# A change to a kernel

A Trainium2 kernel in raw Bass. Each change is traced through the code before it is run; then its result is given, and at the end why.

## The inputs

From the reference program:

~~~python
D_MODEL = 1024
BATCH = 1
SEQ = 512
DEPTH = 1
LRU_WIDTH = D_MODEL // 2
LRU_HEADS = 8
LRU_HEAD_DIM = LRU_WIDTH // LRU_HEADS
CONV_WIDTH = 4
LRU_C = 8.0
POOL_WIDTH = D_MODEL // 2
POOL_WINDOWS = (2, 4, 8, 16)
POOL_GROUPS = len(POOL_WINDOWS)
POOL_GROUP_DIM = POOL_WIDTH // POOL_GROUPS
MIX_WIDTH = LRU_WIDTH + POOL_WIDTH
IN_WIDTH = 2 * LRU_WIDTH + POOL_WIDTH
N_EXPERTS = 32
TOP_K = 4
D_EXPERT = D_MODEL
SWIGLU_LIMIT = 7.0
SWIGLU_ALPHA = 1.702
EXPERT_BLOCK = 256
NORM_EPS = 1e-6
kernel_name = "hybrid_rglru_pool_moe_adaln"
_drawn_inputs = setup_inputs
def setup_inputs(seed: int = 0) -> dict:
    key = jax.random.key(seed)
    ks = jax.random.split(key, 28)
    f32 = jnp.float32
    nrm = lambda k, shape, s: jax.random.normal(k, shape, f32) * s
    gain = lambda k: 1.0 + 0.05 * jax.random.normal(k, (DEPTH, D_MODEL), f32)
    u = jax.random.uniform(ks[13], (DEPTH, LRU_WIDTH), f32, minval=0.9, maxval=0.999)
    p = u ** (1.0 / LRU_C)
    lru_lambda = jnp.log(p) - jnp.log1p(-p)
    return {
        "x": nrm(ks[0], (BATCH, SEQ, D_MODEL), 1.0),
        "c": nrm(ks[1], (BATCH, D_MODEL), 1.0),
        "w_ada": nrm(ks[2], (DEPTH, D_MODEL, 6 * D_MODEL), D_MODEL ** -0.5),
        "b_ada": nrm(ks[3], (DEPTH, 6 * D_MODEL), 0.02),
        "norm_mix_pre": gain(ks[4]),
        "norm_mix_post": gain(ks[5]),
        "w_in": nrm(ks[6], (DEPTH, D_MODEL, IN_WIDTH), D_MODEL ** -0.5),
        "conv_w": nrm(ks[7], (DEPTH, CONV_WIDTH, LRU_WIDTH), CONV_WIDTH ** -0.5),
        "conv_b": nrm(ks[8], (DEPTH, LRU_WIDTH), 0.02),
        "gate_a_w": nrm(ks[9], (DEPTH, LRU_HEADS, LRU_HEAD_DIM, LRU_HEAD_DIM), LRU_HEAD_DIM ** -0.5),
        "gate_a_b": nrm(ks[10], (DEPTH, LRU_WIDTH), 0.02),
        "gate_x_w": nrm(ks[11], (DEPTH, LRU_HEADS, LRU_HEAD_DIM, LRU_HEAD_DIM), LRU_HEAD_DIM ** -0.5),
        "gate_x_b": nrm(ks[12], (DEPTH, LRU_WIDTH), 0.02),
        "lru_lambda": lru_lambda,
        "pool_w": nrm(ks[14], (DEPTH, POOL_GROUPS, POOL_GROUP_DIM, POOL_GROUP_DIM), POOL_GROUP_DIM ** -0.5),
        "pool_b": nrm(ks[15], (DEPTH, POOL_WIDTH), 0.02),
        "pool_scale": 1.0 + 0.05 * jax.random.normal(ks[16], (DEPTH, POOL_WIDTH), f32),
        "w_out": nrm(ks[17], (DEPTH, MIX_WIDTH, D_MODEL), MIX_WIDTH ** -0.5),
        "norm_ffn_pre": gain(ks[18]),
        "norm_ffn_post": gain(ks[19]),
        "router_w": nrm(ks[20], (DEPTH, D_MODEL, N_EXPERTS), D_MODEL ** -0.5),
        "router_b": nrm(ks[21], (DEPTH, N_EXPERTS), 0.01),
        "expert_w1": nrm(ks[22], (DEPTH, N_EXPERTS, D_MODEL, 2 * D_EXPERT), D_MODEL ** -0.5),
        "expert_b1": nrm(ks[23], (DEPTH, N_EXPERTS, 2 * D_EXPERT), 0.02),
        "expert_w2": nrm(ks[24], (DEPTH, N_EXPERTS, D_EXPERT, D_MODEL), D_EXPERT ** -0.5),
        "expert_b2": nrm(ks[25], (DEPTH, N_EXPERTS, D_MODEL), 0.02),
    }
def setup_inputs(seed=0):
    import zlib
    import numpy as np
    out = dict(_drawn_inputs(seed))
    spreads = {}
    factors = {'gate_a_b': 5.559,
     'gate_x_b': 4.89,
     'pool_b': 3.29,
     'router_b': 3.249,
     'expert_b1': 5.988,
     'expert_b2': 8.0}
    for name, (base, spread) in spreads.items():
        noise = np.random.default_rng([zlib.crc32(name.encode()), seed]).standard_normal(out[name].shape)
        drawn = base * np.exp(spread * noise) if base else spread * noise
        out[name] = __import__('jax').numpy.asarray(drawn.astype(out[name].dtype))
    for name, factor in factors.items():
        out[name] = (out[name] * factor).astype(out[name].dtype)
    return out
~~~

## The kernel

This version passes the check below. Parts that the changes do not touch are left out, as marked.

~~~python
import concourse.bass as bass
from concourse import mybir
from contextlib import ExitStack
def hybrid_layer(nc, x, c, w_ada, b_ada, norm_mix_pre, norm_mix_post, w_in, conv_w, conv_b, gate_a_w, gate_a_b,
                 gate_x_w, gate_x_b, lru_lambda, pool_w, pool_b, pool_scale, w_out, norm_ffn_pre, norm_ffn_post,
                 router_w, router_b, expert_w1, expert_b1, expert_w2, expert_b2, out):
    fp32, i32, u32 = mybir.dt.float32, mybir.dt.int32, mybir.dt.uint32
    ALU, ACT, AX = mybir.AluOpType, mybir.ActivationFunctionType, mybir.AxisListType
    P = 128
    T, D = x.shape[1], x.shape[2]
    TT = T // P
    KT = D // P
    E, F2 = expert_w1.shape[1], expert_w1.shape[3]
    F = F2 // 2
    TOPK = 4
    FT = w_in.shape[2] // P // 3
    CONV = conv_w.shape[1]
    LRU_C, EPS, LIMIT, ALPHA = 8.0, 1e-6, 7.0, 1.702
    J = 4
    H = 32
    QW = D // J
    QM = QW // P
    UW = F2 // J
    N2 = 2
    HW = D // N2
    YP = N2 * H
    STEPS_MAX = T * TOPK // (2 * H) + E
    NQ = 2 * STEPS_MAX + 4
    EMPTY = 1 << 20
    PADC, PADP = CONV - 1, 15
    VECS = 72
    h_rows = nc.dram_tensor("h_rows", (T * J, QW), fp32).ap()
    y_rows = nc.dram_tensor("y_rows", (T * TOPK * N2, HW), fp32).ap()
    x1_rows = nc.dram_tensor("x1_rows", (T, D), fp32).ap()
    h_store = h_rows.rearrange("(t j) c -> t (j c)", j=J)
# ... lines 36 to 40 left out
    w2_v = expert_w2[0].rearrange("e (c p r) n -> e p c (r n)", p=P, r=2)
    ctx = ExitStack()
    with ctx:
        def sb(name, shape, dt=fp32):
            return ctx.enter_context(nc.sbuf_tensor(name, shape, dt))
        def sem(name):
            return ctx.enter_context(nc.semaphore(name))
        def sems(name, n):
            return [sem(f"{name}{i}") for i in range(n)]
        W1 = sb("W1", [P, 2, KT, F2])
        W2 = sb("W2", [P, J, 2, D])
        OV = sb("OV", [P, 6656])
# ... lines 53 to 56 left out
        G = sb("G", [P, TT, E])
        ident = sb("ident", [P, P])
        ones = sb("ones", [P, P])
# ... lines 60 to 62 left out
        stat = sb("stat", [P, 8, TT])
        def carver(area):
            at = [0]
            def take(*shape):
                n = 1
                for size in shape:
                    n *= size
                v = area[:, at[0]:at[0] + n]
                at[0] += n
                assert at[0] <= area.shape[1], (at[0], area.shape)
                if len(shape) > 1:
                    names = "abcd"[:len(shape)]
                    v = v.rearrange(f"p ({' '.join(names)}) -> p {' '.join(names)}", **dict(zip(names, shape)))
                return v
            return take
        def flat(v):
            return v.rearrange("p a b -> p (a b)")
# ... lines 80 to 82 left out
        HALF = KT // 2
        A_lo, A_hi = flat(W1[:, 0, 0:HALF, :]), flat(W1[:, 0, HALF:KT, :])
        B_lo, B_hi = flat(W1[:, 1, 0:HALF, :]), flat(W1[:, 1, HALF:KT, :])
        ADA_RING, AK = 3, 2
        take = carver(A_lo)
# ... lines 88 to 95 left out
        take = carver(A_hi)
# ... lines 97 to 106 left out
        take = carver(B_lo)
# ... lines 108 to 111 left out
        take = carver(B_hi)
# ... lines 113 to 118 left out
        B_HI = B_hi.shape[1]
# ... lines 120 to 122 left out
        TK = TT * TOPK
        take = carver(B_hi)
# ... lines 125 to 130 left out
        take = carver(OV[:, KT * T:])
        ada_rows = take(3, HW)
        gain_rows = take(2, HW)
        take = carver(OV[:, KT * T:])
        iota_q = take(NQ)
        iota_t = take(P)
        iota_e = take(E)
# ... lines 138 to 145 left out
        exp_f = take(4, E)
        exp_i = take(3, E).bitcast(i32)
# ... lines 148 to 151 left out
        idx_f = take(2, NQ)
        idx_e = take(NQ)
        idx_n = take(NQ).bitcast(i32)
        take = carver(OV)
        xg = [take(QW), take(QW)]
        xT = take(2, QM, P)
        u_sb = take(2, UW)
# ... lines 159 to 161 left out
        sel_e = take(2, P)
        b1_cur = take(UW)
        y_part = [take(HW)[0:YP], take(HW)[0:YP]]
        take = carver(OV[:, 5888:])
        same_j = take(P)
        hot_row = take(E + 1)
        idx = take(2, NQ // 2, 2).bitcast(i32)
        counts = OV[0:1, 6656 - 4 * E:6656].rearrange("p (a e) -> p a e", a=4).bitcast(i32)
        y_all = carver(flat(W1[:, 1, :, :]))(TT, TOPK, D)
        take = carver(flat(W1[:, 0, :, :]))
        x1_back = take(TT, D)
# ... lines 173 to 176 left out
        G_T = take(TT, P)
        bank = [ctx.enter_context(nc.psum_tensor(f"bank{i}", [P, 512], fp32)) for i in range(8)]
        R = 4
# ... lines 180 to 235 left out
        route_const = sem("route_const")
# ... lines 237 to 240 left out
        counts_ok = sem("counts_ok")
# ... lines 242 to 249 left out
        dve_chain = sem("dve_chain")
        act_chain = sem("act_chain")
        pool_chain = sem("pool_chain")
        w1_in = [sems(f"w1_in{s}_", KT) for s in range(2)]
        w2_in = sems("w2_in", J)
        b1_in = sem("b1_in")
        bias_const = sem("bias_const")
        sel_e_ok = sem("sel_e_ok")
        b1_ps = sem("b1_ps")
        b1_ok = sem("b1_ok")
# ... lines 260 to 297 left out
        COL = {name: CONV * FT + n * FT for n, name in enumerate(
# ... lines 299 to 304 left out
        GELU = 2.0 * (2.0 / 3.141592653589793) ** 0.5
        def u_parts(hf):
            return u_sb[:, hf, :].rearrange("p (n two) -> p n two", two=2)
        def col(name, f):
            return cols[:, COL[name] + f:COL[name] + f + 1]
        def flat3(v):
            return v.rearrange("p a b c -> p (a b c)")
        block = ctx.enter_context(nc.Block())
        def apart(engine):
            engine.sem_inc(apart_n, 1)
        def linker(engine, chain):
            n = [0]
            def link(instruction):
                n[0] += 1
                instruction.then_inc(chain, 1)
                engine.wait_ge(chain, n[0])
            return link
        def load_w1(sp, e, slot, k):
            sp.dma_start(W1[:, slot, k, :], w1_v[bass.ds(e, 1), :, k, :].rearrange("e p n -> p (e n)"))\
                .then_inc(w1_in[slot][k], 16)
        def load_w2(engine, e, c, experts=w2_v):
            engine.dma_start(W2[:, c, :, :].rearrange("p r n -> p (r n)"),
                             experts[bass.ds(e, 1), :, c, :].rearrange("e p n -> p (e n)")).then_inc(w2_in[c], 16)
        @block.sync
        def _(sp):
            for i in range(TT):
                sp.dma_start(x1[:, i, :], x[0, i * P:(i + 1) * P, :]).then_inc(x_in[i], 16)
            def load_ada(n):
                v, kk = n // (KT // AK), n % (KT // AK)
                if n >= ADA_RING:
                    sp.wait_ge(ada_used, n - ADA_RING + 1)
                sp.dma_start(ada_ring[:, n % ADA_RING, :, :],
                             w_ada_v[:, kk * AK:(kk + 1) * AK, v * D:(v + 1) * D]).then_inc(ada_in[n % ADA_RING], 16)
            def load_win(part, slot):
                sp.dma_start(win_ring[:, slot, :, :], w_in_v[:, :, part * FT * P:(part + 1) * FT * P])\
                    .then_inc(win_in[slot], 16)
            PIECES = KT // AK
# ... lines 342 to 364 left out
            sp.wait_ge(evac, number["logits", TT - 1] + 1)
            sp.wait_ge(counts_ok, 4)
            for k in range(KT):
                sp.sem_inc(w1_in[1][k], 16)
            load = sp.value_load(counts[0:1, 3, 1:2], min_val=0, max_val=16)
            with sp.If(load > 0):
                for k in range(HALF):
                    load_w1(sp, 1, 1, k)
            sp.wait_ge(idx_ok, 1)
            with sp.If(load > 0):
                for k in range(HALF, KT):
                    load_w1(sp, 1, 1, k)
            step, landed = sp.alloc_register("sp_step"), [sp.alloc_register(f"sp_landed{v}") for v in range(2)]
            sp.reg_mov(step, 0)
            full = sp.alloc_register("sp_full")
            sp.reg_mov(full, 0)
            sp.reg_mov(landed[0], 16)
            sp.reg_mov(landed[1], 16)
            sp.reg_add(landed[1], landed[1], load)
            def add_steps(e):
                n_steps = sp.value_load(counts[0:1, 0, e], min_val=0, max_val=T // (2 * H))
                sp.reg_add(step, step, n_steps)
                n_full = sp.value_load(counts[0:1, 2, e], min_val=0, max_val=T // (2 * H))
                sp.reg_add(full, full, n_full)
            def all_up(s, f):
                sp.wait_ge(u_ps[0], s + 1)
                apart(sp)
                sp.wait_ge(u_ps[1], f + 1)
                apart(sp)
            with sp.Fori(1, E // 2) as pair:
                for slot in range(2):
                    e = 2 * pair + slot
                    add_steps(bass.ds(e - 2, 1))
                    load = sp.value_load(counts[0:1, 3, bass.ds(e, 1)], min_val=0, max_val=16)
                    with sp.If(load > 0):
                        s = sp.snap(step, min_val=0, max_val=STEPS_MAX)
                        f = sp.snap(full, min_val=0, max_val=STEPS_MAX)
                        value = sp.snap(landed[slot], min_val=16, max_val=16 * E)
                        sp.reg_add(landed[slot], landed[slot], 16)
                        for k in range(KT):
# ... lines 405 to 408 left out
                                apart(sp)
                            else:
                                all_up(s, f)
                            load_w1(sp, e, slot, k)
                    sp.nop()
            add_steps(slice(E - 2, E - 1))
            all_up(sp.snap(step, min_val=0, max_val=STEPS_MAX), sp.snap(full, min_val=0, max_val=STEPS_MAX))
# ... lines 416 to 427 left out
        def _(pool):
            link = linker(pool, pool_chain)
            link(nc.gpsimd.memset(ident[:, :], 0.0))
            nc.gpsimd.affine_select(out=ident[:, :], in_=ident[:, :], compare_op=ALU.not_equal, fill=1.0, base=0,
                                    pattern=[[-1, P]], channel_multiplier=1).then_inc(ident_ok, 1)
            nc.gpsimd.memset(ones[:, :], 1.0).then_inc(ident_ok, 1)
            pool.wait_ge(ident_ok, 1)
            by_group = ident[:, :].rearrange("p (g t) -> p g t", t=H)
# ... lines 436 to 455 left out
            pool.dma_start(router_sb, router_w[0].rearrange("(k p) e -> p k e", p=P)).then_inc(router_in, 16)
            pool.dma_start(router_bias, router_b[0:1, :].to_broadcast([P, E])).then_inc(router_in, 16)
            nc.gpsimd.memset(xb_pad[:, :, 0:PADP], 0.0).then_inc(pads_ok, 1)
            nc.gpsimd.iota(inv_count, [[1, PADP + 1]], base=1, channel_multiplier=0,
                           allow_small_or_imprecise_dtypes=True).then_inc(window_ok, 1)
            pool.wait_ge(pool_const, 1)
            L = T + PADP
            for g in range(FT):
# ... lines 464 to 473 left out
                link(nc.gpsimd.tensor_tensor(p_out[:, 0:w - 1], cur[:, PADP:PADP + w - 1], inv_count[:, 0:w - 1], ALU.mult))
                nc.gpsimd.tensor_tensor(p_out, p_out, xb, ALU.subtract).then_inc(pool_ok, 1)
                pool.wait_ge(pool_ok, g + 1)
            pool.wait_ge(bc_ps, 3)
            IMP = dict(allow_small_or_imprecise_dtypes=True)
            nc.gpsimd.iota(iota_q, [[1, NQ]], base=0, channel_multiplier=0, **IMP).then_inc(route_const, 1)
            nc.gpsimd.iota(iota_t, [[0, J], [1, H]], base=0, channel_multiplier=0, **IMP).then_inc(route_const, 1)
            nc.gpsimd.iota(iota_e, [[1, E]], base=0, channel_multiplier=0, **IMP).then_inc(route_const, 1)
            nc.gpsimd.iota(tok_no, [[P * TOPK, TT], [1, TOPK]], base=1, channel_multiplier=TOPK, **IMP)\
                .then_inc(route_const, 1)
            nc.gpsimd.iota(same_j.bitcast(i32), [[-1, J], [0, H]], base=P, channel_multiplier=1).then_inc(bias_const, 1)
            nc.gpsimd.iota(hot_row.bitcast(i32), [[-J, E + 1]], base=P, channel_multiplier=1).then_inc(bias_const, 1)
            link(nc.gpsimd.memset(upper, 1.0))
            nc.gpsimd.affine_select(out=upper, in_=upper, compare_op=ALU.is_gt, fill=0.0, base=0,
                                    pattern=[[1, P]], channel_multiplier=-1).then_inc(route_const, 1)
            for i in range(TT):
                pool.wait_ge(hn_ok, i + 1)
# ... lines 491 to 497 left out
            for hf in range(2):
                nc.gpsimd.memset(y_sb[hf], 0.0).then_inc(y_ok[hf], 1)
            for s in range(2):
                pool.wait_ge(h_stored[s], 16 * TT // 2)
            pool.wait_ge(idx_ok, 1)
            def gather(step):
                nc.gpsimd.tensor_copy(src_cur[:, :].rearrange("p (a b) -> p a b", a=1), idx[:, 0, bass.ds(step, 1), :])\
                    .then_inc(src_ok, 1)
                pool.wait_ge(src_ok, step + 1)
                apart(pool)
                for hf in range(2):
                    pool.indirect_dma_start(xg[hf], None, h_rows, bass.IndirectOffsetOnAxis(ap=src_cur[:, hf:hf + 1], axis=0),
                                            bounds_check=T * J - 1, oob_is_err=False).then_inc(xg_in, 16)
            def scatter(hf, n, step):
                pool.wait_ge(y_ok[hf], n + 1)
                nc.gpsimd.tensor_copy(dst_cur[hf][:, :].rearrange("p (a b) -> p a b", a=1),
                                      idx[0:YP, 1, bass.ds(step, 1), hf:hf + 1]).then_inc(dst_ok[hf], 1)
                pool.wait_ge(dst_ok[hf], n + 1)
                apart(pool)
                pool.indirect_dma_start(y_rows, bass.IndirectOffsetOnAxis(ap=dst_cur[hf][:, 0:1], axis=0), y_sb[hf], None,
                                        bounds_check=T * TOPK * N2 - 1, oob_is_err=False).then_inc(y_stored[hf], 16)
            NOTHING = NQ // 2 - 1
# ... lines 520 to 529 left out
            def scatter_next(hf):
                at = pool.snap(out_step, min_val=0, max_val=NOTHING)
                n = at if hf == 0 else pool.snap(out_full, min_val=0, max_val=STEPS_MAX)
                scatter(hf, n + 1, at)
# ... lines 534 to 574 left out
        def _(act):
# ... lines 576 to 593 left out
            def root(v):
                roots[0] += 1
                act.wait_ge(ms_ok, roots[0])
                nc.scalar.activation(v, v, ACT.Sqrt).then_inc(rms_ok, 1)
# ... lines 598 to 601 left out
            def take_out(what):
                n = number[what]
                act.wait_ge(prod, n + 1)
                return bank[n % R]
# ... lines 606 to 661 left out
            def x1_square(i):
                act.wait_ge(x1_ok, i + 1)
                nc.scalar.activation(junk, x1[:, i, :], ACT.Square, accum_out=stat[:, 5, i:i + 1]).then_inc(x1_sq, 1)
                act.wait_ge(x1_sq, i + 1)
                root(stat[:, 6, i:i + 1])
# ... lines 667 to 690 left out
            def take_xT(hf):
                nc.scalar.activation(flat(xT[:, hf, :, :]), bank[2][:, hf * QW:hf * QW + QW], ACT.Copy).then_inc(xT_ok[hf], 1)
            def sigmoid(hf, n):
                act.wait_ge(glu_ok[hf], n + 1)
                nc.scalar.activation(sig[:, hf, :], u_parts(hf)[:, :, 0], ACT.Sigmoid, scale=ALPHA).then_inc(sig_ok[hf], 1)
            def take_gT(hf, n, free):
                act.wait_ge(gT_ps[hf], n + 1)
                act.wait_ge(y_ps[hf], free + 1)
                nc.scalar.activation(flat(gT[:, hf, :, :]), gT_bank[hf][:, 0:QW], ACT.Copy).then_inc(gT_ok[hf], 1)
            act.wait_ge(xT_ps, 1)
            for hf in range(2):
                take_xT(hf)
            act.wait_ge(counts_ok, 4)
            step, full = act.alloc_register("act_step"), act.alloc_register("act_full")
            turned = act.alloc_register("act_turned")
# ... lines 706 to 709 left out
            def turn_first(free_step):
                take_gT(0, act.snap(turned, min_val=0, max_val=4 * STEPS_MAX), free_step)
                act.reg_add(turned, turned, 1)
            def expert(e):
                n_halves = act.value_load(counts[0:1, 1, e], min_val=0, max_val=T // H)
                n_full = act.value_load(counts[0:1, 2, e], min_val=0, max_val=T // (2 * H))
                with act.If(n_halves > 0):
                    act.wait_ge(b1_ps, act.snap(biased, min_val=0, max_val=E) + 1)
                    nc.scalar.activation(b1_cur, b1_bank[:, :], ACT.Copy).then_inc(b1_ok, 1)
                    act.reg_add(biased, biased, 1)
                    with act.If(n_full > 0):
                        with act.Fori(0, n_full):
                            s = act.snap(step, min_val=0, max_val=STEPS_MAX)
                            f = act.snap(full, min_val=0, max_val=STEPS_MAX)
                            d = act.snap(down_step, min_val=0, max_val=STEPS_MAX)
                            sigmoid(0, s)
                            act.wait_ge(xT_ps, s + 2)
                            take_xT(0)
                            turn_first(d)
                            sigmoid(1, f)
                            act.wait_ge(u_ps[1], f + 2)
                            take_xT(1)
                            act.reg_add(full, full, 1)
                            act.reg_add(step, step, 1)
                    with act.If((n_halves & 1) > 0):
                        s = act.snap(step, min_val=0, max_val=STEPS_MAX)
                        d = act.snap(down_step, min_val=0, max_val=STEPS_MAX)
                        sigmoid(0, s)
                        act.wait_ge(xT_ps, s + 2)
                        for hf in range(2):
                            take_xT(hf)
                        turn_first(d)
                        act.reg_add(step, step, 1)
                    with act.If(n_full > 0):
                        with act.Fori(0, n_full):
                            d = act.snap(down_step, min_val=0, max_val=STEPS_MAX)
                            f = act.snap(down_full, min_val=0, max_val=STEPS_MAX)
                            take_gT(1, f, f)
                            turn_first(d + 1)
                            act.reg_add(down_full, down_full, 1)
                            act.reg_add(down_step, down_step, 1)
                    with act.If((n_halves & 1) > 0):
                        act.reg_add(down_step, down_step, 1)
                act.nop()
            landed = act.alloc_register("act_landed")
            act.reg_mov(landed, 16)
            with act.Fori(0, E - 1) as e:
                expert(bass.ds(e, 1))
                load = act.value_load(counts[0:1, 3, bass.ds(e + 1, 1)], min_val=0, max_val=16)
                with act.If(load > 0):
                    d = act.snap(down_step, min_val=0, max_val=STEPS_MAX)
                    f = act.snap(down_full, min_val=0, max_val=STEPS_MAX)
                    value = act.snap(landed, min_val=16, max_val=16 * E)
                    for part in range(J):
                        if part < J - 1:
                            act.wait_ge(w2_used, (J - 1) * d + (part + 1))
                            apart(act)
                        else:
# ... lines 768 to 770 left out
                            apart(act)
                        act.wait_ge(w2_in[part], value)
                        apart(act)
                        load_w2(act, e, part, w2_v[1:E])
                    act.reg_add(landed, landed, 16)
                act.nop()
            expert(slice(E - 1, E))
# ... lines 778 to 788 left out
        def _(dve):
            link = linker(dve, dve_chain)
            TS, STT, TTo = nc.vector.tensor_scalar, nc.vector.scalar_tensor_tensor, nc.vector.tensor_tensor
            nc.vector.memset(OV[:, KT * T:], 0.0).then_inc(rows_zero, 1)
            nc.vector.memset(gate_f_row[:, :], 0.0).then_inc(rows_zero, 1)
            nc.vector.memset(b1_all[:, :], 0.0).then_inc(rows_zero, 1)
            link(nc.vector.memset(xa_pad[:, :, 0:PADC], 0.0))
            rms_n = [0]
            def rstd(dst, src, link=link):
                rms_n[0] += 1
                TS(dst, src, 1.0 / D, EPS, ALU.mult, ALU.add).then_inc(ms_ok, 1)
                dve.wait_ge(rms_ok, rms_n[0])
                link(nc.vector.reciprocal(dst, dst))
# ... lines 802 to 804 left out
            lam = cols[:, COL["lru_lambda"]:COL["lru_lambda"] + FT]
            STT(lru_c[:, 0, :], lam, -1.0, lam, ALU.mult, ALU.max).then_inc(lam_abs_ok, 1)
            dve.wait_ge(c_sig_ok, 1)
            link(TTo(c_sig, c_sig, c_col, ALU.mult))
            nc.vector.tensor_copy(c_rep, c_sig.unsqueeze(2).to_broadcast([P, KT, H])).then_inc(c_ok, 1)
            for i in range(TT):
                dve.wait_ge(x_sq, i + 1)
# ... lines 812 to 832 left out
            def mod_raw(v):
                dve.wait_ge(ada_used, (v + 1) * (KT // AK))
                nc.vector.tensor_copy(conv_x[:, v, :], bank[6 + v % 2][:, :]).then_inc(mod_row, 1)
# ... lines 836 to 853 left out
            def by_half(v):
                return v.rearrange("p v (n m) -> p v n m", n=N2)
# ... lines 856 to 860 left out
            for f in range(FT):
                dve.wait_ge(evac, number["xa", f] + 1)
                y = conv_x[:, f, :]
                for k in range(CONV):
# ... lines 865 to 870 left out
                    else:
                        STT(y, src, w, y, ALU.mult, ALU.add).then_inc(conv_ok, 1)
                if f % 2:
                    mod_vector(2 + f // 2)
# ... lines 875 to 877 left out
            def gelu_end(f):
                dve.wait_ge(gel_sig, f + 1)
                link(TTo(gel, gel, ga[:, f % 2, :], ALU.mult))
                TTo(catT[:, f, :], catT[:, f, :], gel, ALU.mult).then_inc(gel_ok, 1)
            for f in range(FT):
                dve.wait_ge(lru_in, 3 * f + 3)
                th, b = tanh_m[:, f % 2, :], igate[:, f % 2, :]
                STT(th, decay2[:, f % 2, :], 1.0, th, ALU.add, ALU.mult).then_inc(m2_ok, 1)
                link(TTo(b, b, conv_x[:, f, :], ALU.mult))
                dve.wait_ge(root_ok, f + 1)
# ... lines 888 to 898 left out
                link(TS(gel, gel, 0.044715, 1.0, ALU.mult, ALU.add))
                TTo(gel, gel, g, ALU.mult).then_inc(gel_in, 1)
            gelu_end(FT - 1)
            def over(v, axis, *shape):
                return v.unsqueeze(axis).to_broadcast(list(shape))
            def route_tile(i):
                dve.wait_ge(evac, number["logits", i] + 1)
                if i == 0:
                    dve.wait_ge(router_in, 32)
                    dve.wait_ge(route_const, 5)
                link(TTo(logits[:, i, :], logits[:, i, :], router_bias, ALU.add))
                link(nc.vector.max(top[:, i, :], logits[:, i, :]))
                link(nc.vector.max_index(top_i[:, i, :], top[:, i, :], logits[:, i, :]))
# ... lines 912 to 916 left out
            for i in range(TT):
# ... lines 918 to 923 left out
                link(STT(m, m, stat[:, 4, i:i + 1], bc[:, 0, :], ALU.mult, ALU.mult))
                TTo(x1[:, i, :], x1[:, i, :], m, ALU.add).then_inc(x1_ok, 1)
                dve.wait_ge(x1_ok, i + 1)
                dve.wait_ge(x1_sq, i + 1)
# ... lines 928 to 932 left out
                link(STT(h, x1[:, i, :], stat[:, 6, i:i + 1], bc[:, 2, :], ALU.mult, ALU.mult))
                TTo(h, h, bc[:, 1, :], ALU.add).then_inc(hn_ok, 1)
                if i >= 2:
                    route_tile(i - 2)
# ... lines 937 to 940 left out
            route_tile(TT - 1)
            TTo(top_d, top[:, :, 0:TOPK], top[:, :, 0:1].to_broadcast([P, TT, TOPK]), ALU.subtract).then_inc(top_ok, 1)
            dve.wait_ge(rank_ok, 1)
            link(TS(exp_i[:, 0, :], bank[5][:, 0:E], float(H - 1), None, ALU.add))
            link(TS(exp_i[:, 1, :], exp_i[:, 0, :], 5, None, ALU.arith_shift_right))
            link(TS(exp_i[:, 0, :], exp_i[:, 1, :], 1, None, ALU.add))
            link(TS(exp_i[:, 2, :], exp_i[:, 0, :], 1, None, ALU.arith_shift_right))
            link(nc.vector.tensor_copy(exp_f[:, 0, :], exp_i[:, 2, :]))
            link(nc.vector.tensor_tensor_scan(exp_f[:, 1, :], ones[:, 0:E], exp_f[:, 0, :], 0.0, ALU.mult, ALU.add))
            link(TTo(exp_f[:, 2, :], exp_f[:, 1, :], exp_f[:, 0, :], ALU.subtract))
            link(TS(exp_f[:, 3, :], exp_f[:, 2, :], float(2 * H), None, ALU.mult))
            link(TTo(slot_e[:, 0:TT - 1, :], bank[4][:, 0:(TT - 1) * E].rearrange("p (i e) -> p i e", e=E),
                     over(exp_f[:, 3, :], 1, P, TT - 1, E), ALU.add))
            dve.wait_ge(rank_ok, 2)
# ... lines 955 to 958 left out
            link(TS(tk_i[:, 1, :], tk_i[:, 0, :], 5, None, ALU.arith_shift_right))
            link(TS(tk_i[:, 2, :], tk_i[:, 0, :], H - 1, None, ALU.bitwise_and))
            link(nc.vector.tensor_copy(tk_f[:, 2:4, :], tk_i[:, 1:3, :]))
            for n in range(TK):
                TS(hot_t[:, n, :], iota_t, tk_f[:, 3, n:n + 1], None, ALU.is_equal).then_inc(slots_ok, 1)
                TS(slot_val[:, n, :], iota_q, tk_f[:, 2, n:n + 1], tok_no[:, n:n + 1], ALU.is_equal, ALU.mult)\
                    .then_inc(slots_ok, 1)
            link(TS(exp_i[:, 0, :], exp_i[:, 1, :], 1, None, ALU.arith_shift_right))
            nc.vector.tensor_copy(counts[0:1, 0, :], exp_i[0:1, 2, :]).then_inc(counts_ok, 1)
            nc.vector.tensor_copy(counts[0:1, 1, :], exp_i[0:1, 1, :]).then_inc(counts_ok, 1)
            nc.vector.tensor_copy(counts[0:1, 2, :], exp_i[0:1, 0, :]).then_inc(counts_ok, 1)
            link(TS(exp_f[:, 0, :], exp_i[:, 2, :], 1.0, 16.0, ALU.min, ALU.mult))
            link(nc.vector.memset(exp_f[:, 0, 0:1], 16.0))
            link(nc.vector.tensor_copy(counts[0:1, 3, :], exp_f[0:1, 0, :]))
            dve.sem_inc(counts_ok, 1)
            dve.wait_ge(top_exp, 1)
            link(nc.vector.reduce_sum(top_d[:, :, 0], top_e, axis=AX.X))
            link(nc.vector.reciprocal(top_d[:, :, 1], top_d[:, :, 0]))
# ... lines 977 to 992 left out
            link(TS(idx_f[:, 0, :], idx_n, j_off[:, 0:1], None, ALU.add))
            TTo(idx.rearrange("p v s h -> p v (s h)"), idx_f, over(idx_e, 1, P, 2, NQ), ALU.add).then_inc(idx_ok, 1)
            dve.wait_ge(idx_ok, 1)
            def activate(hf, n, k):
# ... lines 997 to 999 left out
                dve.wait_ge(u_ps[hf], n + 2)
                TTo(u_sb[:, hf, :], bank[hf][:, :], b1_cur, ALU.add).then_inc(u_ok[hf], 1)
                dve.wait_ge(u_ok[hf], n + 2)
                TS(gate, gate, LIMIT, None, ALU.min).then_inc(glu_ok[hf], 1)
                TS(lin, lin, LIMIT, -LIMIT, ALU.min, ALU.max).then_inc(lin_ok[hf], 1)
                dve.wait_ge(lin_ok[hf], n + 1)
                STT(lin, lin, 1.0, gate, ALU.add, ALU.mult).then_inc(mul_ok[hf], 1)
                dve.wait_ge(mul_ok[hf], n + 1)
                dve.wait_ge(sig_ok[hf], n + 1)
                TTo(act_store[:, bass.ds(k, 1), :], lin.unsqueeze(1), sig[:, hf:hf + 1, :], ALU.mult).then_inc(act_ok, 1)
            def finish(hf, n):
                dve.wait_ge(y_ps[hf], n + 2)
                nc.vector.tensor_copy(y_part[hf], bank[4 + hf][YP:2 * YP, :]).then_inc(y_part_ok, 1)
                dve.reg_add(parts, parts, 1)
                dve.wait_ge(y_part_ok, dve.snap(parts, min_val=1, max_val=2 * STEPS_MAX))
                dve.wait_ge(y_stored[hf], 16 * n + 16)
                TTo(y_sb[hf], bank[4 + hf][0:YP, :], y_part[hf], ALU.add).then_inc(y_ok[hf], 1)
            def select(e, slot):
                TS(sel_e[:, slot, :], same_j, hot_row[:, e], None, ALU.mult).then_inc(sel_e_ok, 1)
            select(slice(0, 1), 0)
            dve.wait_ge(x1_stored, 16 * TT)
            dve.wait_ge(counts_ok, 4)
            step, full = dve.alloc_register("dve_step"), dve.alloc_register("dve_full")
            down_step, down_full = dve.alloc_register("dve_down_step"), dve.alloc_register("dve_down_full")
            parts = dve.alloc_register("dve_parts")
# ... lines 1025 to 1027 left out
            with dve.Fori(0, E // 2) as pair:
                for slot in range(2):
                    e = 2 * pair + slot
                    n_halves = dve.value_load(counts[0:1, 1, bass.ds(e, 1)], min_val=0, max_val=T // H)
                    n_full = dve.value_load(counts[0:1, 2, bass.ds(e, 1)], min_val=0, max_val=T // (2 * H))
                    dve.wait_ge(sel_e_ok, dve.snap(e + 1, min_val=1, max_val=E))
                    select(bass.ds(e + 1, 1), 1 - slot)
                    with dve.If(n_halves > 0):
# ... lines 1036 to 1083 left out
        def _(pe):
# ... lines 1085 to 1088 left out
            def ready(what):
                n = number[what]
                if n >= R:
                    pe.wait_ge(evac, n - R + 1)
                return bank[n % R]
            def mod_piece(n):
                v, kk = n // (KT // AK), n % (KT // AK)
                if v >= 2 and kk == 0:
                    pe.wait_ge(mod_row, v - 1)
                pe.wait_ge(ada_in[n % ADA_RING], 16 * (n // ADA_RING + 1))
                for k in range(AK):
                    for half in range(N2):
                        g = N2 * k + half
                        last = mm(bank[6 + v % 2][H * g:H * g + H, :], c_rep[:, kk * AK + k, :],
                                  ada_ring[:, n % ADA_RING, k, HW * half:HW * half + HW], start=(kk == 0),
                                  stop=(kk == KT // AK - 1))
                last.then_inc(ada_used, 1)
            def mod_turn(v):
                pe.wait_ge(mod_row, v + 1)
                for m in range(KT // N2):
                    at = (v * (KT // N2) + m) * N2
                    last = mm(bank[5][:, at:at + N2], conv_x[:, v, m * P:(m + 1) * P], sel2[:, 0:N2], start=True, stop=True)
                return last
            def turn_xn(k):
                ps = ready(("xT", k))
                for i in range(TT):
                    last = tr(ps[:, i * P:(i + 1) * P], xn[:, i, k * P:(k + 1) * P], ident[:, :])
                last.then_inc(prod, 1)
            PIECES = KT // AK
# ... lines 1118 to 1129 left out
            def u_part(name, slot, count):
                pe.wait_ge(win_in[slot], 16 * count)
                for f in range(FT):
                    ps = ready((name, f))
                    for k in range(KT):
                        if name == "xa" and f == 0:
                            pe.wait_ge(evac, k + 1)
                        last = mm(ps[:, :], win_ring[:, slot, k, f * P:(f + 1) * P], hT[:, k, :], start=(k == 0),
                                  stop=(k == KT - 1))
                    last.then_inc(prod, 1)
                    yield f
# ... lines 1141 to 1148 left out
            for f in range(FT):
                if f == FT - 1:
                    pe.wait_ge(pool_in, 16)
                    for g in range(FT):
                        pe.wait_ge(pool_ok, g + 1)
                        ps = ready(("pool", g))
                        mm(ps[:, :], pool_sb[:, g, :], catT[:, FT + g, :], start=True, stop=True).then_inc(prod, 1)
                pe.wait_ge(conv_ok, f + 1)
                for n, name in enumerate(("r", "i")):
                    ps = ready((name, f))
                    mm(ps[:, :], gate_bd[:, n, f, :], conv_x[:, f, :], start=True, stop=True).then_inc(prod, 1)
                next(ga_parts)
            def spread_row(v):
                for half in range(N2):
                    last = mm(bank[4 + 2 * (v % 2) + half][:, :], sel2[:, half:half + 1].to_broadcast([P, P]),
                              ada_rows[:, v, :], start=True, stop=True)
                last.then_inc(bc_ps, 1)
# ... lines 1166 to 1171 left out
            def mix(i, n, ps, ks):
                for k in ks:
                    last = mm(ps[:, :], catT[:, k, i * P:(i + 1) * P], w_out_sb[:, k, n * 512:(n + 1) * 512],
                              start=(k == FT), stop=(k == FT - 1))
                return last
            first = [ready(("mix", 0, n)) for n in range(2)]
            FIRST_KS = list(range(FT, KT)) + list(range(FT - 1))
# ... lines 1179 to 1185 left out
            def rank_add(to, b):
                place = bank[7][:, 0:E] if to == TT - 1 else bank[4][:, to * E:(to + 1) * E]
                return mm(place, upper if to == b else ones[:, :], sel[:, b, :], start=(b == 0), stop=(b == to))
            def total_add(b):
                return mm(bank[5][:, 0:E], ones[:, :], sel[:, b, :], start=(b == 0), stop=(b == TT - 1))
            pe.wait_ge(router_in, 32)
            for what in order[number["mix", 0, 1] + 1:]:
                i = what[1]
                if what == ("logits", TT - 1):
                    pe.wait_ge(route_const, 5)
                    pe.wait_ge(bc_ok, 6)
                    pe.wait_ge(sel_ok, TT - 1)
                    for to in range(TT - 1):
# ... lines 1199 to 1218 left out
            pe.wait_ge(sel_ok, TT)
            total_add(TT - 1).then_inc(rank_ok, 1)
            rank_add(TT - 1, TT - 1).then_inc(rank_ok, 1)
            for n in range(TK):
                pe.wait_ge(slots_ok, 2 * n + 2)
                last = mm(bank[6][:, 0:NQ], hot_t[:, n, :], slot_val[:, n, :], start=(n == 0),
                          stop=(n == TK - 1))
            last.then_inc(table_ok, 1)
            def transpose_x(s, first=False):
                pe.wait_ge(xg_in, 32 * s + 32)
                if not first:
                    for hf in range(2):
                        pe.wait_ge(xT_ok[hf], s)
                for hf in range(2):
                    for m in range(QM):
                        at = (hf * QM + m) * P
                        last = tr(bank[2][:, at:at + P], xg[hf][:, m * P:(m + 1) * P], ident[:, :])
                last.then_inc(xT_ps, 1)
# ... lines 1237 to 1250 left out
            def turn(hf):
                for r in range(2):
                    last = tr(gT_bank[hf][:, r * P:(r + 1) * P], act_store[:, hf, r::2], ident[:, :])
                last.then_inc(gT_ps[hf], 1)
            def turn_first():
                pe.wait_ge(gT_ok[0], pe.snap(turned, min_val=0, max_val=4 * STEPS_MAX) + 1)
                turn(0)
                pe.reg_add(turned, turned, 1)
# ... lines 1259 to 1293 left out
            def load_halves(e):
                pe.reg_mov(halves, pe.value_load(counts_row[0:1, bass.ds(e, 1)], min_val=0, max_val=T // H))
# ... lines 1296 to 1381 left out
_INS = ["x", "c", "w_ada", "b_ada", "norm_mix_pre", "norm_mix_post", "w_in", "conv_w", "conv_b", "gate_a_w", "gate_a_b",
        "gate_x_w", "gate_x_b", "lru_lambda", "pool_w", "pool_b", "pool_scale", "w_out", "norm_ffn_pre",
        "norm_ffn_post", "router_w", "router_b", "expert_w1", "expert_b1", "expert_w2", "expert_b2"]
def kernel(**inputs):
# ... lines 1386 to 1391 left out
    for name in _INS:
        a = _np.ascontiguousarray(inputs[name])
        arrays[f"in_{name}"] = a
        args.append(nc.dram_tensor(f"in_{name}", a.shape, _mybir.dt.from_np(a.dtype), kind="ExternalInput").ap())
    out = nc.dram_tensor("out_0", arrays["in_x"].shape, _mybir.dt.float32, kind="ExternalOutput").ap()
# ... lines 1397 to 1400 left out
~~~

## The check

Each version is built for the chip and then run in the instruction-level simulator with its race detector on. The run must end, and the outputs must be finite and agree with the reference within bounds. A version can fail by a data race, a semaphore race, a deadlock, NaN or inf, wrong values, a read of memory that it has not written, or a refusal by the build. The simulator fills memory that was never written with NaN and refuses most reads of bytes that still belong to an earlier tile. The race detector takes semaphore waits and drains, with what follows from them, as order. Queue order serves between TensorE's matmuls and transposes, except in the row-tile case below; on another engine it does not order a compute instruction's write after an earlier compute instruction's read, whatever the distance. It also counts as data races, when nothing orders them, two engines on one PSUM bank and 32-partition quadrant, reads included; two matmuls from different row tiles of one tiling mode into one bank and quadrant; and two Pool instructions in which different Q7 cores both read or both write the same 16 partitions, the cores being counted from each operand's start partition. A wait on an engine's compute instruction covers its earlier compute instructions. Most reads of SBUF or PSUM bytes last written under another tensor's name are refused, padding included.

## Change 1, to the kernel above

~~~diff
--- before.py
+++ after.py
@@ -29,6 +29,7 @@
     EMPTY = 1 << 20
     PADC, PADP = CONV - 1, 15
     VECS = 72
+    NPOS = E + 1
     h_rows = nc.dram_tensor("h_rows", (T * J, QW), fp32).ap()
     y_rows = nc.dram_tensor("y_rows", (T * TOPK * N2, HW), fp32).ap()
     x1_rows = nc.dram_tensor("x1_rows", (T, D), fp32).ap()
@@ -152,6 +153,12 @@
         idx_f = take(2, NQ)
         idx_e = take(NQ)
         idx_n = take(NQ).bitcast(i32)
+        take = carver(B_hi[:, KT * T + 3 * D:])
+        by_expert = take(8)
+        steps_by = take(1)
+        key_row, compare, before_row = take(E), take(E), take(E)
+        place = take(NPOS)
+        iota_id = take(1)
         take = carver(OV)
         xg = [take(QW), take(QW)]
         xT = take(2, QM, P)
@@ -166,7 +173,7 @@
         same_j = take(P)
         hot_row = take(E + 1)
         idx = take(2, NQ // 2, 2).bitcast(i32)
-        counts = OV[0:1, 6656 - 4 * E:6656].rearrange("p (a e) -> p a e", a=4).bitcast(i32)
+        counts = OV[0:1, 6656 - 4 * NPOS:6656].rearrange("p (a e) -> p a e", a=4).bitcast(i32)
         y_all = carver(flat(W1[:, 1, :, :]))(TT, TOPK, D)
         take = carver(flat(W1[:, 0, :, :]))
         x1_back = take(TT, D)
@@ -253,6 +260,11 @@
         w1_in = [sems(f"w1_in{s}_", KT) for s in range(2)]
         w2_in = sems("w2_in", J)
         b1_in = sem("b1_in")
+        place_ok = sem("place_ok")
+        pos_ok = sem("pos_ok")
+        rows_ok = sem("rows_ok")
+        start_ok = sem("start_ok")
+        list_ok = sem("list_ok")
         bias_const = sem("bias_const")
         sel_e_ok = sem("sel_e_ok")
         b1_ps = sem("b1_ps")
@@ -366,21 +378,28 @@
             sp.wait_ge(counts_ok, 4)
             for k in range(KT):
                 sp.sem_inc(w1_in[1][k], 16)
-            load = sp.value_load(counts[0:1, 3, 1:2], min_val=0, max_val=16)
+            def steps_of(i):
+                return sp.value_load(counts[0:1, 0, bass.ds(i, 1)], min_val=0, max_val=T // (2 * H))
+            def expert_at(i):
+                return sp.value_load(counts[0:1, 3, bass.ds(i, 1)], min_val=0, max_val=E - 1)
+            load = steps_of(1)
+            second = expert_at(1)
             with sp.If(load > 0):
                 for k in range(HALF):
-                    load_w1(sp, 1, 1, k)
+                    load_w1(sp, second, 1, k)
             sp.wait_ge(idx_ok, 1)
             with sp.If(load > 0):
                 for k in range(HALF, KT):
-                    load_w1(sp, 1, 1, k)
+                    load_w1(sp, second, 1, k)
             step, landed = sp.alloc_register("sp_step"), [sp.alloc_register(f"sp_landed{v}") for v in range(2)]
             sp.reg_mov(step, 0)
             full = sp.alloc_register("sp_full")
             sp.reg_mov(full, 0)
             sp.reg_mov(landed[0], 16)
             sp.reg_mov(landed[1], 16)
-            sp.reg_add(landed[1], landed[1], load)
+            with sp.If(load > 0):
+                sp.reg_add(landed[1], landed[1], 16)
+            sp.nop()
             def add_steps(e):
                 n_steps = sp.value_load(counts[0:1, 0, e], min_val=0, max_val=T // (2 * H))
                 sp.reg_add(step, step, n_steps)
@@ -395,7 +414,8 @@
                 for slot in range(2):
                     e = 2 * pair + slot
                     add_steps(bass.ds(e - 2, 1))
-                    load = sp.value_load(counts[0:1, 3, bass.ds(e, 1)], min_val=0, max_val=16)
+                    load = steps_of(e)
+                    expert = expert_at(e)
                     with sp.If(load > 0):
                         s = sp.snap(step, min_val=0, max_val=STEPS_MAX)
                         f = sp.snap(full, min_val=0, max_val=STEPS_MAX)
@@ -409,7 +429,7 @@
                                 apart(sp)
                             else:
                                 all_up(s, f)
-                            load_w1(sp, e, slot, k)
+                            load_w1(sp, expert, slot, k)
                     sp.nop()
             add_steps(slice(E - 2, E - 1))
             all_up(sp.snap(step, min_val=0, max_val=STEPS_MAX), sp.snap(full, min_val=0, max_val=STEPS_MAX))
@@ -478,6 +498,7 @@
             IMP = dict(allow_small_or_imprecise_dtypes=True)
             nc.gpsimd.iota(iota_q, [[1, NQ]], base=0, channel_multiplier=0, **IMP).then_inc(route_const, 1)
             nc.gpsimd.iota(iota_t, [[0, J], [1, H]], base=0, channel_multiplier=0, **IMP).then_inc(route_const, 1)
+            nc.gpsimd.iota(iota_id, [[0, 1]], base=0, channel_multiplier=1, **IMP).then_inc(route_const, 1)
             nc.gpsimd.iota(iota_e, [[1, E]], base=0, channel_multiplier=0, **IMP).then_inc(route_const, 1)
             nc.gpsimd.iota(tok_no, [[P * TOPK, TT], [1, TOPK]], base=1, channel_multiplier=TOPK, **IMP)\
                 .then_inc(route_const, 1)
@@ -755,7 +776,8 @@
             act.reg_mov(landed, 16)
             with act.Fori(0, E - 1) as e:
                 expert(bass.ds(e, 1))
-                load = act.value_load(counts[0:1, 3, bass.ds(e + 1, 1)], min_val=0, max_val=16)
+                load = act.value_load(counts[0:1, 0, bass.ds(e + 1, 1)], min_val=0, max_val=T // (2 * H))
+                following = act.value_load(counts[0:1, 3, bass.ds(e + 1, 1)], min_val=0, max_val=E - 1)
                 with act.If(load > 0):
                     d = act.snap(down_step, min_val=0, max_val=STEPS_MAX)
                     f = act.snap(down_full, min_val=0, max_val=STEPS_MAX)
@@ -771,7 +793,7 @@
                             apart(act)
                         act.wait_ge(w2_in[part], value)
                         apart(act)
-                        load_w2(act, e, part, w2_v[1:E])
+                        load_w2(act, following, part)
                     act.reg_add(landed, landed, 16)
                 act.nop()
             expert(slice(E - 1, E))
@@ -905,7 +927,7 @@
                 dve.wait_ge(evac, number["logits", i] + 1)
                 if i == 0:
                     dve.wait_ge(router_in, 32)
-                    dve.wait_ge(route_const, 5)
+                    dve.wait_ge(route_const, 6)
                 link(TTo(logits[:, i, :], logits[:, i, :], router_bias, ALU.add))
                 link(nc.vector.max(top[:, i, :], logits[:, i, :]))
                 link(nc.vector.max_index(top_i[:, i, :], top[:, i, :], logits[:, i, :]))
@@ -945,10 +967,36 @@
             link(TS(exp_i[:, 1, :], exp_i[:, 0, :], 5, None, ALU.arith_shift_right))
             link(TS(exp_i[:, 0, :], exp_i[:, 1, :], 1, None, ALU.add))
             link(TS(exp_i[:, 2, :], exp_i[:, 0, :], 1, None, ALU.arith_shift_right))
-            link(nc.vector.tensor_copy(exp_f[:, 0, :], exp_i[:, 2, :]))
-            link(nc.vector.tensor_tensor_scan(exp_f[:, 1, :], ones[:, 0:E], exp_f[:, 0, :], 0.0, ALU.mult, ALU.add))
-            link(TTo(exp_f[:, 2, :], exp_f[:, 1, :], exp_f[:, 0, :], ALU.subtract))
-            link(TS(exp_f[:, 3, :], exp_f[:, 2, :], float(2 * H), None, ALU.mult))
+            def by(n):
+                return by_expert[0:E, n:n + 1]
+            halves_f, diag = exp_f[0:E, 0, :], ident[0:E, 0:E]
+            key, cmp = key_row[0:E, :], compare[0:E, :]
+            link(nc.vector.tensor_copy(halves_f, exp_i[0:E, 1, :]))
+            link(STT(key, halves_f, float(E), iota_e[0:E, :], ALU.mult, ALU.subtract))
+            link(nc.vector.memset(key[:, 0:1], -2.0 * E))
+            link(TTo(cmp, key, diag, ALU.mult))
+            link(nc.vector.reduce_sum(by(4), cmp, axis=AX.X))
+            link(TS(cmp, key, by(4), None, ALU.is_gt))
+            link(nc.vector.reduce_sum(by(5), cmp, axis=AX.X))
+            link(TS(cmp, key, 0.0, None, ALU.is_gt))
+            link(nc.vector.reduce_sum(by(6), cmp, axis=AX.X))
+            link(TTo(by(7), by(6), by(5), ALU.subtract))
+            link(TS(by(7), by(7), 2.0, -1.0, ALU.mult, ALU.add))
+            link(TS(by(5), by(5), 2.0, 2.0, ALU.mult, ALU.add))
+            link(TTo(by(5), by(5), by(7), ALU.min))
+            link(STT(by(3), ident[0:E, 0:1], 0.0, by(5), ALU.is_equal, ALU.mult))
+            link(TTo(cmp, exp_i[0:E, 2, :], diag, ALU.mult))
+            nc.vector.reduce_sum(steps_by[0:E, :], cmp, axis=AX.X).then_inc(place_ok, 1)
+            dve.wait_ge(place_ok, 1)
+            link(TTo(cmp, halves_f, diag, ALU.mult))
+            link(nc.vector.reduce_sum(by(0), cmp, axis=AX.X))
+            link(STT(by(2), by(0), 1.0, ident[0:E, 0:1], ALU.min, ALU.max))
+            link(nc.vector.tensor_copy(by(1), iota_id[0:E, :]))
+            TS(place[0:E, :], iota_q[0:E, 0:NPOS], by(3), by(2), ALU.is_equal, ALU.mult).then_inc(place_ok, 1)
+            dve.wait_ge(pos_ok, 1)
+            TS(before_row[0:E, :], bank[6][0:E, 0:E], by(3), None, ALU.is_gt).then_inc(rows_ok, 1)
+            dve.wait_ge(start_ok, 1)
+            link(TS(exp_f[:, 3, :], bank[6][:, 64:64 + E], float(2 * H), None, ALU.mult))
             link(TTo(slot_e[:, 0:TT - 1, :], bank[4][:, 0:(TT - 1) * E].rearrange("p (i e) -> p i e", e=E),
                      over(exp_f[:, 3, :], 1, P, TT - 1, E), ALU.add))
             dve.wait_ge(rank_ok, 2)
@@ -959,18 +1007,18 @@
             link(TS(tk_i[:, 1, :], tk_i[:, 0, :], 5, None, ALU.arith_shift_right))
             link(TS(tk_i[:, 2, :], tk_i[:, 0, :], H - 1, None, ALU.bitwise_and))
             link(nc.vector.tensor_copy(tk_f[:, 2:4, :], tk_i[:, 1:3, :]))
+            link(nc.vector.memset(counts[:, :, :].rearrange("p a e -> p (a e)"), 0))
+            dve.wait_ge(list_ok, 1)
+            link(nc.vector.tensor_copy(counts[0:1, 1, :], bank[5][0:1, 64:64 + NPOS]))
+            nc.vector.tensor_copy(counts[0:1, 3, :], bank[5][0:1, 128:128 + NPOS]).then_inc(counts_ok, 1)
+            link(TS(counts[0:1, 0, :], counts[0:1, 1, :], 1, None, ALU.add))
+            TS(counts[0:1, 0, :], counts[0:1, 0, :], 1, None, ALU.arith_shift_right).then_inc(counts_ok, 1)
+            TS(counts[0:1, 2, :], counts[0:1, 1, :], 1, None, ALU.arith_shift_right).then_inc(counts_ok, 1)
+            dve.sem_inc(counts_ok, 1)
             for n in range(TK):
                 TS(hot_t[:, n, :], iota_t, tk_f[:, 3, n:n + 1], None, ALU.is_equal).then_inc(slots_ok, 1)
                 TS(slot_val[:, n, :], iota_q, tk_f[:, 2, n:n + 1], tok_no[:, n:n + 1], ALU.is_equal, ALU.mult)\
                     .then_inc(slots_ok, 1)
-            link(TS(exp_i[:, 0, :], exp_i[:, 1, :], 1, None, ALU.arith_shift_right))
-            nc.vector.tensor_copy(counts[0:1, 0, :], exp_i[0:1, 2, :]).then_inc(counts_ok, 1)
-            nc.vector.tensor_copy(counts[0:1, 1, :], exp_i[0:1, 1, :]).then_inc(counts_ok, 1)
-            nc.vector.tensor_copy(counts[0:1, 2, :], exp_i[0:1, 0, :]).then_inc(counts_ok, 1)
-            link(TS(exp_f[:, 0, :], exp_i[:, 2, :], 1.0, 16.0, ALU.min, ALU.mult))
-            link(nc.vector.memset(exp_f[:, 0, 0:1], 16.0))
-            link(nc.vector.tensor_copy(counts[0:1, 3, :], exp_f[0:1, 0, :]))
-            dve.sem_inc(counts_ok, 1)
             dve.wait_ge(top_exp, 1)
             link(nc.vector.reduce_sum(top_d[:, :, 0], top_e, axis=AX.X))
             link(nc.vector.reciprocal(top_d[:, :, 1], top_d[:, :, 0]))
@@ -1014,11 +1062,12 @@
                 dve.wait_ge(y_part_ok, dve.snap(parts, min_val=1, max_val=2 * STEPS_MAX))
                 dve.wait_ge(y_stored[hf], 16 * n + 16)
                 TTo(y_sb[hf], bank[4 + hf][0:YP, :], y_part[hf], ALU.add).then_inc(y_ok[hf], 1)
-            def select(e, slot):
-                TS(sel_e[:, slot, :], same_j, hot_row[:, e], None, ALU.mult).then_inc(sel_e_ok, 1)
+            def select(i, slot):
+                e = dve.value_load(counts[0:1, 3, i], min_val=0, max_val=E - 1)
+                TS(sel_e[:, slot, :], same_j, hot_row[:, bass.ds(e, 1)], None, ALU.mult).then_inc(sel_e_ok, 1)
+            dve.wait_ge(counts_ok, 4)
             select(slice(0, 1), 0)
             dve.wait_ge(x1_stored, 16 * TT)
-            dve.wait_ge(counts_ok, 4)
             step, full = dve.alloc_register("dve_step"), dve.alloc_register("dve_full")
             down_step, down_full = dve.alloc_register("dve_down_step"), dve.alloc_register("dve_down_full")
             parts = dve.alloc_register("dve_parts")
@@ -1192,7 +1241,7 @@
             for what in order[number["mix", 0, 1] + 1:]:
                 i = what[1]
                 if what == ("logits", TT - 1):
-                    pe.wait_ge(route_const, 5)
+                    pe.wait_ge(route_const, 6)
                     pe.wait_ge(bc_ok, 6)
                     pe.wait_ge(sel_ok, TT - 1)
                     for to in range(TT - 1):
@@ -1219,6 +1268,17 @@
             pe.wait_ge(sel_ok, TT)
             total_add(TT - 1).then_inc(rank_ok, 1)
             rank_add(TT - 1, TT - 1).then_inc(rank_ok, 1)
+            pe.wait_ge(place_ok, 1)
+            mm(bank[6][0:E, 0:E], by_expert[0:E, 3:4].to_broadcast([E, E]), ident[0:E, 0:E], start=True, stop=True)\
+                .then_inc(pos_ok, 1)
+            pe.wait_ge(place_ok, 2)
+            pe.wait_ge(rows_ok, 1)
+            mm(bank[6][:, 64:64 + E], steps_by[0:E, :].to_broadcast([E, P]), before_row[0:E, :], start=True, stop=True)\
+                .then_inc(start_ok, 1)
+            for v in range(2):
+                last = mm(bank[5][0:1, 64 + 64 * v:64 + 64 * v + NPOS], by_expert[0:E, v:v + 1], place[0:E, :], start=True,
+                          stop=True)
+            last.then_inc(list_ok, 1)
             for n in range(TK):
                 pe.wait_ge(slots_ok, 2 * n + 2)
                 last = mm(bank[6][:, 0:NQ], hot_t[:, n, :], slot_val[:, n, :], start=(n == 0),
~~~

### Trace

1. The hunks in order.
 - `NPOS = E + 1` is 33.
 - Carver at `B_hi[:, KT * T + 3 * D:]`: `by_expert` (8), `steps_by` (1), three rows of 32, `place` (33), `iota_id` (1).
 - `counts` grows from 4x32 to 4x33.
 - Five semaphores: `place_ok`, `pos_ok`, `rows_ok`, `start_ok`, `list_ok`.
 - SP: loads use steps from row 0 and an expert number from row 3; `landed[1]` is raised under an If.
 - Pool: one more iota on `route_const`.
 - ACT: `following` replaces `e` with `w2_v[1:E]`.
 - DVE: wait 6; rank computation instead of the scan; `counts` filled before the slot loop; `select` looks up the expert after `counts_ok`.
 - PE: wait 6; four small matmuls into banks 6 and 5.

2. Space. `B_hi` has 4 x 2048 = 8192 columns; 4096 + 3072 = 7168, and 139 more gives 7307, so it fits. `counts` covers OV 6524 to 6655. The neighbour carve from 5888 is 128 + 33 + 264 (NQ = 132), ending at 6313. No overlap there. `gain_rows` covers 5632 to 6655, so the four new columns lie in the same earlier area as the old `counts`. The other `B_hi` carvings are left out, so the earlier owner of columns 7168 to 7306 is not visible.

3. `route_const`. Increments: `iota_q`, `iota_t`, `iota_id`, `iota_e`, `tok_no`, `upper`, six in all. Both printed waits became 6, so `iota_id` is written before DVE copies it.

4. Does the ordering give each active expert one position? `total_add` uses `ones`, so every partition has all totals. `key` is 32 x halves - e, with -64 in column 0. An active expert has key at least 32 - 31 = 1; an inactive one, -1 to -31. `by(4)` is the own key by the diagonal, `by(5)` the rank r, `by(6)` the active number A (expert 0 excluded). The position is min(2r + 2, 2(A - r) - 1).
 - A = 3: r = 0 gives 2, r = 1 gives 3, r = 2 gives 1.
 - A = 31: r = 0 gives 2, r = 14 gives 30, r = 15 gives 31, r = 30 gives 1.
 Active experts fill 1 to A once each. Inactive ones get negative odd numbers, which match nothing in `iota_q`. `STT(by(3), ident[0:E, 0:1], 0.0, by(5), ALU.is_equal, ALU.mult)` makes expert 0's position 0. The mapping is a permutation.

5. Do starts and list agree? `pos_ok`'s matmul puts pos[n] in every row; `before_row[e, n]` is pos[n] > pos[e]; its product with `steps_by` sums the steps of earlier positions. Inactive experts contribute 0 steps. The list matmuls give halves and number per position, zero where none. `by(2)` is 1 for active experts and for expert 0. Numbers are at most 512, exact in fp32. Then steps = (halves + 1) >> 1 and full = halves >> 1, as before. If expert 0 is empty, its position simply has zero steps. The gather order follows `exp_f[:, 3, :]`, hence positions, and loads use the number at the same position.

6. Can PE and DVE wait on each other for ever? DVE raises `place_ok` to 1, then to 2, and only then waits for `pos_ok`. PE waits for 1, raises `pos_ok`, waits for 2 and for `rows_ok`; DVE supplies `rows_ok` after `pos_ok`. PE raises `start_ok`, then `list_ok`, before its first `slots_ok` wait. DVE waits for `start_ok`, `rank_ok` 2 (already issued by PE earlier), `list_ok`, then raises `slots_ok`. No cycle.

7. PSUM collisions, which the Trainium skill's PSUM page counts per bank and quadrant. Bank 6: the first matmul ends at `pos_ok`; DVE reads; PE's next write there waits for `rows_ok`. DVE reads columns 64 to 95 after `start_ok`, while PE writes bank 5. The table matmul into bank 6 needs `slots_ok` 2, issued after that linked read. Bank 5: DVE's linked total read precedes `place_ok` 1; the list is read after `list_ok`. Each `start=True` clears bits only, and no group is open in either bank. Earlier readers of bank 6 as spread rows are covered by `bc_ok` 6. All small operands start at partition 0, so row tile 0 is used throughout. Closed.

8. SBUF reads by PE. `by(3)` is linked before `place_ok` 1. While PE reads column 3, DVE writes columns 0, 1, 2 only. `steps_by` carries `place_ok` 1; `place`, `by(0)` and `by(1)` are before `place_ok` 2; `before_row` carries `rows_ok`. DVE's reuse of `cmp` after the unlinked `reduce_sum` stands behind `dve.wait_ge(place_ok, 1)`.

9. Is `counts_ok` 4 a completion signal now that the last instructions are not linked? `sem_inc` may fire early, but 4 also needs the three increments on the row 3 copy and both final shifts. The row 1 copy and the first row 0 operation are linked, and the memset is linked before. So all rows have landed at 4.

10. `counts_ok` now comes before the slot loop, and SP starts `load_w1(sp, second, 1, k)` for k 0 to 3, which is `B_lo`. Could that overwrite `hot_t` or `slot_val`? The carve following `TK` is of `B_hi`, whose load still waits for `idx_ok`. The lines naming its members are left out, but the SP split by HALF fits that. DVE raises `idx_ok` at the end of the table work, after PE's reads of the new `B_hi` names.

11. Indices and loads. SP's first looked-up load is position 1; the loop covers 2 to 31. ACT's last trip is e = 30, loading position 31 through the whole `w2_v`, replacing the old offset view. `landed[1]` rises by 16 only when steps are nonzero, matching the old 16 or 0. Expert 0 stays at position 0, consistent with the earlier assumption that the first weights are expert 0's. DVE's last `select` reads position 32, inside NPOS and zeroed by the memset, so it picks number 0. The first `select` now follows `counts_ok` 4.

12. Operand legality. `TTo(cmp, exp_i[0:E, 2, :], diag, ALU.mult)` mixes int32 and fp32; the Trainium skill states that VectorE computes in fp32 and converts integers. Each DVE instruction has at most one PSUM tensor input. Shifts remain separate from the adds and act on int32. Pool's new iota writes SBUF only. The broadcast stationary operands have the form already used with `sel2`.

13. Left out: PE's `counts_row` definition, `activate`, `down` and parts of `route_tile`. `counts_row` and the printed `value_load`s take positions through `counts`, so a uniform meaning survives as far as printed.

14. Weighing: no printed line leads to a failure. The riskiest access is the new `B_hi` storage, closed at its end by the `idx_ok` wait before the upper-half load; its earlier owner remains unseen. The next is the early `counts_ok`, closed by the four separate increments. The forecast is a pass, with the residual risk in a race or overwritten value over hidden carvings.

Verdict before the run: it passes the check (chance of passing: 77 in 100).

### Result

The version passed the check. It also gave the right result on a Trainium2 chip.

## Why change 1 passed

A near version failed with a data race:

~~~text
RaceCondition: Single-core race (core 0)
WRITE(W1) without proper synchronization with prior op READ(W1) which is DVE instruction #191, but this WRITE is only synchronized with DVE instructions through #190.
Prior Instruction I-2058 : DVE TensorReduce wait:S[dve_chain]>=126 out=[dt.float32@W1_set+31752:[[32768, 32], [1, 1]]] in=[dt.float32@W1_set+31785:[[32768, 32], [1, 32]]] op=AluOpType.add axis=AxisListType.X  update:S[place_ok]++1
Current Instruction I-2059 : DVE TensorTensor out=[dt.float32@W1_set+31785:[[32768, 32], [1, 32]]] in=[dt.float32@OV_set+4982:[[6656, 32], [1, 32]], dt.float32@ident_set:[[128, 32], [1, 32]]] op=AluOpType.mult  update:S[dve_chain]++1
~~~

From that version to this one:

~~~diff
--- before.py
+++ after.py
@@ -988,4 +988,5 @@
             link(TTo(cmp, exp_i[0:E, 2, :], diag, ALU.mult))
             nc.vector.reduce_sum(steps_by[0:E, :], cmp, axis=AX.X).then_inc(place_ok, 1)
+            dve.wait_ge(place_ok, 1)
             link(TTo(cmp, halves_f, diag, ALU.mult))
             link(nc.vector.reduce_sum(by(0), cmp, axis=AX.X))
@@ -1009,6 +1010,6 @@
             link(nc.vector.memset(counts[:, :, :].rearrange("p a e -> p (a e)"), 0))
             dve.wait_ge(list_ok, 1)
-            link(nc.vector.tensor_copy(counts[0:1, 1, :], bank[7][0:1, 64:64 + NPOS]))
-            nc.vector.tensor_copy(counts[0:1, 3, :], bank[7][0:1, 128:128 + NPOS]).then_inc(counts_ok, 1)
+            link(nc.vector.tensor_copy(counts[0:1, 1, :], bank[5][0:1, 64:64 + NPOS]))
+            nc.vector.tensor_copy(counts[0:1, 3, :], bank[5][0:1, 128:128 + NPOS]).then_inc(counts_ok, 1)
             link(TS(counts[0:1, 0, :], counts[0:1, 1, :], 1, None, ALU.add))
             TS(counts[0:1, 0, :], counts[0:1, 0, :], 1, None, ALU.arith_shift_right).then_inc(counts_ok, 1)
@@ -1276,5 +1277,5 @@
                 .then_inc(start_ok, 1)
             for v in range(2):
-                last = mm(bank[7][0:1, 64 + 64 * v:64 + 64 * v + NPOS], by_expert[0:E, v:v + 1], place[0:E, :], start=True,
+                last = mm(bank[5][0:1, 64 + 64 * v:64 + 64 * v + NPOS], by_expert[0:E, v:v + 1], place[0:E, :], start=True,
                           stop=True)
             last.then_inc(list_ok, 1)
~~~

The easiest break is the reuse of `cmp`. `nc.vector.reduce_sum(steps_by[0:E, :], cmp, axis=AX.X).then_inc(place_ok, 1)` is not wrapped in `link`, because its increment goes to PE, and the next DVE instruction overwrites what it reads: `link(TTo(cmp, halves_f, diag, ALU.mult))`. `dve.wait_ge(place_ok, 1)` between them makes DVE wait for that reduce.

The near version lacks this line. Its message names the pair: I-2058, the reduce reading `W1_set+31785`, and I-2059, the multiply writing the same address, ordered only through DVE #190. That address is `compare`: `B_hi` starts at 24576, plus 7168, plus 8 + 1 + 32.

The deciding rule is the check's, and the message applies it: outside TensorE, queue order does not order a compute instruction's write after an earlier compute instruction's read. The Trainium skill's VectorE page says the next op waits for the pipe to empty, except that one that is not held starts earlier, and it calls the wait no data-visibility fence; it measures stale read-after-write, not this case. No chip run of the near version is shown.

The near version also put the lists in `bank[7]`, which holds the last tile's ranks. A PE write beside DVE's read there is a likely second hazard; the message does not name it. The passing version uses `bank[5]`, whose totals were read by a linked instruction before `place_ok`.

The trace in hindsight. The forecast was right. Step 8 decided it: it found the unlinked `reduce_sum` and the wait behind it, which is the near version's fault. Step 14 ranked the `B_hi` storage and the early `counts_ok` as riskiest instead.

Step 11 is false in "zeroed by the memset": the row 3 copy is `NPOS` = 33 wide and overwrites position 32. The zero comes from the matmul, since no position exceeds 31 and column 32 of `place` is all zero.

Step 4 is false in "The mapping is a permutation": inactive experts get negative odd positions. It is one-to-one, with expert 0 at 0 and the A active experts at 1 to A.

Steps 2, 10 and 13 rested on left-out lines; the pass settles their doubts for the checked run. Step 13 also lists `activate` as left out, but DVE's `activate` is printed except for three lines.

To carry over. When a change chains VectorE instructions through a reused scratch buffer, check each instruction whose increment goes to another engine's semaphore: if a following VectorE instruction overwrites what it reads, VectorE must first wait on that increment or on one that implies it, or make an explicit drain.
